# A change to a kernel

A Trainium2 kernel in raw Bass. Each change is traced through the code before it is run; then its result is given, and at the end why.

## The inputs

From the reference program:

~~~python
D_MODEL = 1024
BATCH = 1
SEQ = 256
DEPTH = 2
GRID_W = 64
N_HEADS = 16
HEAD_DIM = D_MODEL // N_HEADS
MAX_WIN_ROWS = 8
WIN_COLS = 16
COL_QBLOCK = 16
COL_BAND = COL_QBLOCK + WIN_COLS
NEG_INF = -1e30
CONV_WIDTH = 3
PEER_HEADS = 8
PEER_N_KEYS = 128
PEER_N_EXPERTS = PEER_N_KEYS * PEER_N_KEYS
PEER_TOPK = 16
PEER_KEY_DIM = 256
PEER_HALF_DIM = PEER_KEY_DIM // 2
PEER_TOK_CHUNK = 128
N_MIXERS = 2
RMS_EPS = 1e-6
HEAD_DIM_2 = 64
ROPE_THETA = 10000.0
NORM_EPS = 1e-6
Q_BLOCK = 128
NEG_INF_2 = -1e30
FORCE_SELECT = 1e9
NSA_HEADS = 8
NSA_KV_GROUPS = 2
NSA_HEADS_PER_GROUP = NSA_HEADS // NSA_KV_GROUPS
NSA_CMP_LEN = 32
NSA_CMP_STRIDE = 16
NSA_SEL_LEN = 64
NSA_SEL_TOPK = 16
NSA_WINDOW = 512
NSA_BRANCHES = 3
MOBA_HEADS = 8
MOBA_BLOCK = 256
MOBA_TOPK = 3
MEM_LEN = 256
MEM_HEADS = 4
RET_HEADS = 4
RET_QK_DIM = D_MODEL // RET_HEADS
RET_V_DIM = 2 * D_MODEL // RET_HEADS
RET_CHUNK = 128
NSA_Q_W = NSA_HEADS * HEAD_DIM_2
NSA_KV_W = NSA_KV_GROUPS * HEAD_DIM_2
def setup_inputs(seed=0):
    out = dict(first_inputs(seed))
    for name, value in second_inputs(seed + 1).items():
        if name != "x":
            out[name + "_2"] = value
    return out
def setup_inputs(seed=0):
    import zlib
    import numpy as np
    out = dict(_drawn_inputs(seed))
    spreads = {}
    factors = {'norm_ffn': 4.047,
     'l0_norm_g_2': 8.0,
     'l0_nsa_gate_b_2': 8.0,
     'l0_cmp_pe_k_2': 8.0,
     'l0_cmp_pe_v_2': 3.538,
     'l1_norm_g_2': 2.773,
     'l1_w_mem_kv_2': 3.07,
     'mem_norm_g_2': 8.0,
     'final_norm_g_2': 2.791}
    for name, (base, spread) in spreads.items():
        noise = np.random.default_rng([zlib.crc32(name.encode()), seed]).standard_normal(out[name].shape)
        drawn = base * np.exp(spread * noise) if base else spread * noise
        out[name] = jnp.asarray(drawn.astype(out[name].dtype))
    for name, factor in factors.items():
        out[name] = (out[name] * factor).astype(out[name].dtype)
    return out
~~~

## The kernel

This version passes the check below. Parts that the changes do not touch are left out, as marked.

~~~python
import math
from contextlib import ExitStack
import numpy as np
import concourse.bass as bass
from concourse import mybir
F32 = mybir.dt.float32
F32R = mybir.dt.float32r
BF16 = mybir.dt.bfloat16
U32 = mybir.dt.uint32
I32 = mybir.dt.int32
ALU = mybir.AluOpType
ACT = mybir.ActivationFunctionType
AX = mybir.AxisListType.X
P = 128
SEQ, D = 256, 1024
TT = SEQ // P
KT = D // P
# ... lines 18 to 22 left out
NA_HEADS, HEAD = 16, 64
PEER_HEADS, N_KEYS, TOPK = 8, 128, 16
# ... lines 25 to 65 left out
assert O_YT + ODD_OUT // P * SEQ <= O_T + 2 * SEQ and O_YT_LOW + ODD_OUT // P * SEQ <= E_TMP
UNIT = 1024
UKT = 2
RAW, SPLIT = 4, 2
# ... lines 70 to 73 left out
FIRST, SLOTS = 72, 54
EXP_TILES, SUM_TILES, CHOICE_TILES = (26, 54), (30, 59), (34, 62)
# ... lines 76 to 83 left out
def tiles_before(q):
    return FIRST + q * SLOTS // QUADS + 1
# ... lines 86 to 90 left out
        self.at = {}
# ... lines 92 to 94 left out
    def add(self, name, count=1, own=True, ring="all"):
# ... lines 96 to 167 left out
      for a in range(NA_HEADS) if at[a] == n]
def na_steps(n):
    return [k for k, (kind, a) in enumerate(NA) if {"S": NA_S, "T": NA_T, "O": NA_O}[kind][a] == n]
EVEN_T_TILES = (8, 7, 9, 0, 1, 10, 2, 3, 4, 5, 6)
EVEN_ROPED = (0, 2, 4, 6, 6, 8, 10, 10, 12, 12, 0)
for _n in range(37):
    if even_heads_at(_n):
        EVEN_PLAN.setdefault((_n // 4, _n % 4), []).insert(0, ("ev", _n))
for _s in range(MEM_HEADS + LAG["O"]):
    ODD_PLAN.setdefault((5 + (_s + 1) // 4, (_s + 1) % 4), []).append(("om", _s))
def build(nc, d, out):
    ctx = ExitStack()
    with ctx:
        def sb(name, shape, dt=F32):
            return ctx.enter_context(nc.sbuf_tensor(name, shape, dt))
        sems = {}
        def sem(name):
            if name not in sems:
                sems[name] = ctx.enter_context(nc.semaphore(name))
            return sems[name]
        place_at = [(nc.sbuf_base + 63) // 64 * 64]
        def place(name, shape, dt=F32, at=None):
            size = math.prod(shape[1:]) * (2 if dt == BF16 else 4)
            if at is None:
                at = place_at[0]
                place_at[0] += (size + 63) // 64 * 64
            place_of[name] = at
# ... lines 195 to 201 stand in the diff
        aux = place("aux", [P, 7456])
        ident = place("ident", [P, P])
        gains = place("gains", [P, len(NORMS), KT])
        small = place("small", [P, 64])
        convw = place("convw", [P, KT, 3])
        pos_i = place("pos_i", [P, TT], I32)
        gate_b = place("gate_b", [P, 24])
        pe_k = place("pe_k", [P, CMP_LEN])
        pe_v = place("pe_v", [P, CMP_LEN])
        w2k = place("w2k", [P, 2, HEAD])
        w2v = place("w2v", [P, HEAD])
        ret_stats = place("ret_stats", [P, RET_HEADS * TT, 2])
        bn = place("bn", [P, TT, 6])
        assert place_at[0] <= nc.sbuf_usable_end, (place_at[0], nc.sbuf_usable_end)
        def parts(name, words, tiles):
            size = tiles * SEQ
            return [place(f"{name}_{p}", [P, tiles, SEQ], F32R, place_of["arena"] + 4 * (words + k * size))
                    for k, p in enumerate("hl")]
        x_raw = parts("x_raw", 0, KT)
        na_out = parts("na_out", L_OT, KT)
        conv_out = parts("conv_out", C_YT, KT)
        mem_in_T = parts("mem_in", E_T, KT)
        ev_out = parts("ev_out", E_YT, EVEN_OUT // P)
        od_out = [place(f"od_out_{p}", [P, ODD_OUT // P, SEQ], F32R, place_of["arena"] + 4 * words)
                  for p, words in zip("hl", (O_YT, O_YT_LOW))]
        x_in = [xh, xl]
        at = place_of["aux"]
        lanes = place("lanes", [P, N_KEYS], BF16, at)
        at += 2 * N_KEYS
        weight_high = place("weight_high", [P, SEQ], F32, at)
        at += 4 * SEQ
        key_pairs = place("key_pairs", [P, SEQ, 2, 2], BF16, at)
        at += 2 * 4 * SEQ
        rest_pairs = place("rest_pairs", [P, 2, SEQ, 2], BF16, at)
        at += 2 * 4 * SEQ
        onehot = place("onehot", [P, RING, QUAD, 2, N_KEYS], BF16, at)
        at += 2 * RING * QUAD * 2 * N_KEYS
        first = place("first", [P, FIRSTS, 3, QUAD, N_KEYS], BF16, at)
        at += 2 * FIRSTS * 3 * QUAD * N_KEYS
        late = place("late", [P, 2, SEQ], F32, at)
        at += 4 * 2 * SEQ
        gh, gl = (place(n, [P, SPLIT, SEQ], F32R, at + k * 4 * SPLIT * SEQ) for k, n in enumerate(("gh", "gl")))
        assert at + 8 * SPLIT * SEQ <= place_of["ident"]
        banks = [ctx.enter_context(nc.psum_tensor(f"bank{b}", [P, 512], F32)) for b in range(8)]
        def view(off, *shape):
            n = math.prod(shape)
            names = "abcd"[:len(shape)]
            v = arena[:, off:off + n]
            if len(shape) == 1:
                return v
            return v.rearrange(f"p ({' '.join(names)}) -> p {' '.join(names)}",
                               **{c: s for c, s in zip(names[1:], shape[1:])})
        def aux_view(off, *shape):
            n = math.prod(shape)
            names = "abcd"[:len(shape)]
            v = aux[:, off:off + n]
            if len(shape) == 1:
                return v
            return v.rearrange(f"p ({' '.join(names)}) -> p {' '.join(names)}",
                               **{c: s for c, s in zip(names[1:], shape[1:])})
        J = Jobs()
        units = []
        first_unit, chunk_end = {}, {}
        def weight(name, w, cols, order=None, chunks=None, rows=None):
            first_unit[name], chunk_end[name] = len(units), []
            for c0, n in chunks or [(c * CHUNK, min(CHUNK, cols - c * CHUNK)) for c in order or range(-(-cols // CHUNK))]:
                for k0 in (g * UKT * P for g in rows or range(w.shape[0] // (UKT * P))):
                    units.append((w[k0:k0 + UKT * P, c0:c0 + n].rearrange("(k p) n -> p k n", p=P), UKT, n))
                chunk_end[name].append(len(units))
        def weight_in(name, w, order):
# ... lines 272 to 326 left out
        def add_jobs(name, chunks, plan):
            for c in range(chunks + 1):
                if c < chunks:
                    J.add(name, 2, own=False, ring="projection")
                for u in range(KT // UKT):
# ... lines 332 to 359 left out
        def bank(j):
            return banks[J.bank[j]]
        filled = [sem(f"bank{b}_filled") for b in range(8)]
        read = [sem(f"bank{b}_read") for b in range(8)]
        def wait_filled(eng, j):
            if j in unit_of:
                eng.wait_ge(units_used, unit_of[j])
# ... lines 367 to 370 left out
        counts = {}
        def count(name):
            counts[name] = counts.get(name, 0) + 1
            return counts[name]
        const_loaded = sem("const_loaded")
        N_CONST = 11
        norm_loaded = sem("identity_and_gains_loaded")
        x_loaded = [sem(f"x{t}_loaded") for t in range(TT)]
        half_done = sem("down_first_half_done")
        landed = [sem(f"raw{s}_landed") for s in range(RAW)]
        hi_ready, lo_ready = sem("unit_high_ready"), sem("unit_low_ready")
        units_used = sem("units_used")
        x_whole, x_high, x_low = sem("x_whole"), sem("x_high"), sem("x_low")
        extra_loaded = {n: sem(f"{n}_loaded") for n in ("bias0", "bias1", "bias2", "bias3", "keys", "cmpw", "decay", "gain", "mem", "masks", "lanes")}
        residual_ready = sem("residual_ready")
        RES = {n: i + 1 for i, n in enumerate(("wo", "peer0", "conv", "peer1", "between", "even", "odd"))}
        dve_step, act_step = sem("dve_step"), sem("act_step")
        squared, scale_ready = sem("norm_squared"), sem("norm_scale_ready")
        exponent = sem("exponent_set")
        summed, row_scale = sem("norm_summed"), sem("norm_row_scale")
        ret_shifted = sem("ret_variance_shifted")
        ret_var, ret_scale = sem("ret_variance"), sem("ret_scale")
        scores_shifted, weights_ready = sem("scores_shifted"), sem("weights_ready")
        top_ready, top_exp = sem("top_ready"), sem("top_exp")
        top_split = sem("choices_split")
        onehots, first_weighted = sem("onehots_ready"), sem("first_keys_weighted")
        rests_weighted = sem("first_keys_weighted_by_rests")
# ... lines 398 to 403 stand in the diff
        cmp_ready, cmp_exp_in, cmp_exp = sem("cmp_ready"), sem("cmp_exp_in"), sem("cmp_exp")
        tables = sem("rope_tables")
        stored_out = sem("output_stored")
        nsa_gate = sem("nsa_gate")
        silu_done = sem("silu_done")
        ret_ready = sem("ret_scores_ready")
        conv_ready = sem("conv_ready")
        final_ready, final_scaled, final_gained = sem("final_ready"), sem("final_scaled"), sem("final_gained")
        gate_in = sem("gate_in")
        first_bank = sem("last_unit_first_bank")
        angle_ready = sem("angle_ready")
        def unit_wait(base, i):
            return i * 4 + base
        def split_groups():
            order, n = {}, 0
            for name, count_ in (("norm_attn", 4), ("na_oT", 4), ("norm_peer0", 4), ("rescaled0", 4), ("norm_conv", 4), ("conv", 4),
                                 ("norm_peer1", 4), ("rescaled1", 4), ("norm_mem", 4), ("norm_even", 4), ("even_yT", 5),
                                 ("norm_odd", 4), ("odd_yT", 9)):
                order[name] = n
                n += count_
            return order
        XG = split_groups()
        s_buf = aux_view(0, 3, TT, SEQ)
        pT_buf = aux_view(1536, 2, 2 * TT, P)
        na_s, na_pT = aux_view(0, 6, TT, SEQ), aux_view(3072, 6, 2 * TT, P)
        ev_s, ev_pT = aux_view(0, 4, TT, SEQ), aux_view(5408, 4, 2 * TT, P)
        def scores_of(name, n):
# ... lines 431 to 449 left out
        acts = view(0, N_KEYS, SEQ)
# ... lines 451 to 478 left out
        na_q, na_k = view(L_QT, KT, SEQ), view(L_KT, KT, SEQ)
# ... lines 480 to 534 left out
        def _(sp):
            for t in range(TT):
                sp.dma_start(resid[:, t, :], d["x"][t * P:(t + 1) * P, :]).then_inc(x_loaded[t], 16)
            def load(n):
                src, kts, cols = units[n]
                if n >= RAW:
                    sp.wait_ge(lo_ready, n - RAW + 1)
                dst = raw[:, n % RAW, 0:kts * cols].rearrange("p (k n) -> p k n", k=kts)
                sp.dma_start(dst, src).then_inc(landed[n % RAW], 16)
            n = 0
            while n < len(units):
# ... lines 546 to 550 left out
                for name in ("w_upT", "w_down"):
                    with sp.Fori(0, N_KEYS // RAW) as i:
                        for k in range(RAW):
                            sp.wait_ge(lo_ready, unit_wait(n + k - RAW + 1, i))
                            src = d[name][bass.ds(i * RAW + (layer * N_KEYS + k), 1)]
# ... lines 556 to 566 left out
        def _(pool):
            def const(dst, src):
                pool.dma_start(dst, src).then_inc(const_loaded, 16)
# ... lines 570 to 586 left out
                    summed_up(pool.tensor_scalar(small[:, 4:6], small[:, 4:6], math.sqrt(D), None, ALU.mult))
                    pool.tensor_tensor(token, small[:, 4:6], small[:, 62:64], ALU.mult).then_inc(row_scale, 1)
                else:
                    pool.tensor_scalar(token, small[:, 4:6], math.sqrt(D), None, ALU.mult).then_inc(row_scale, 1)
            pool.memset(small[:, 58:60], -0.5).then_inc(exponent, 1)
            pool.wait_ge(exponent, 1)
            row_scales("attn")
            const(convw[:], d["conv_w"])
            const(pos_i[:], d["positions"])
            const(gate_b[:], d["gate_b"].partition_broadcast(P))
            const(pe_k[:], d["pe_k"])
            const(pe_v[:], d["pe_v"])
            for dup in range(2):
                const(w2k[dup * HEAD:(dup + 1) * HEAD, 0, :], d["w2_k"])
                const(w2k[dup * HEAD:(dup + 1) * HEAD, 1, :], d["w2_k"])
            const(w2v[0:HEAD, :], d["w2_v"])
            const(w2v[HEAD:P, :], d["w2_v"])
            for g in range(4):
                pool.wait_ge(units_used, 1 + 5 * g)
                pool.dma_start(na_bias[:, 4 * g:4 * g + 4], d["na_bias"][:, 4 * g:4 * g + 4])\
                    .then_inc(extra_loaded[f"bias{g}"], 16)
            def dump(name):
                if DEBUG:
                    pool.wait_ge(residual_ready, 4 * RES[name])
                    pool.dma_start(d["dbg"][RES[name] - 1], resid[:]).then_inc(sem("dbg"), 16)
            for layer, done in enumerate(("wo", "conv")):
                row_scales(f"peer{layer}")
                pool.dma_start(view(P_KEYS, HP, N_KEYS), d["keysT"][layer])\
# ... lines 615 to 620 stand in the diff
                    pool.dma_start(gain_bc, d["norm_final"].partition_broadcast(P)).then_inc(extra_loaded["gain"], 16)
                    pool.dma_start(inv_freq, d["c_inv_freq"].partition_broadcast(P)).then_inc(extra_loaded["masks"], 16)
                    pool.dma_start(causal, d["c_causal"]).then_inc(extra_loaded["masks"], 16)
                    pool.dma_start(cmp_mask, d["c_cmp_mask"]).then_inc(extra_loaded["masks"], 16)
                    pool.wait_ge(units_used, first_unit["down1"] + HALF)
                    for t in range(TT):
                        pool.dma_start(view(0, TT, D)[:, t, :], d["mem"][t * P:(t + 1) * P, :])\
                            .then_inc(extra_loaded["mem"], 16)
                    row_scales("mem")
                row_scales(("conv", "between")[layer])
                dump(("peer0", "peer1")[layer])
            row_scales("even")
            for kv in "kv":
                pool.dma_start(w1[kv], d[f"w1_{kv}"]).then_inc(extra_loaded["cmpw"], 16)
            dump("between")
            row_scales("odd")
            pool.dma_start(decay, d["c_decay"]).then_inc(extra_loaded["decay"], 16)
            pool.dma_start(gain_bc, d["final_norm"].partition_broadcast(P)).then_inc(extra_loaded["gain"], 16)
            dump("even")
            for n in range(TT * RET_HEADS):
                pool.wait_ge(ret_var, n + 1)
                if n:
                    pool.wait_ge(ret_scale, n)
                pool.tensor_scalar(small[:, 4:5], ret_stats[:, n, 1:2], EPS, None, ALU.add).then_inc(ret_shifted, 1)
                pool.wait_ge(ret_shifted, n + 1)
                pool.tensor_tensor(small[:, 30 + n:31 + n], small[:, 4:5], small[:, 58:59], ALU.pow)\
                    .then_inc(ret_scale, 1)
# ... lines 648 to 650 left out
        def _(pe):
            at = [0]
            def take(name, k):
                j = J.of(name, k)
                assert j == at[0], (name, k, j, at[0])
# ... lines 656 to 695 left out
            def project(name, forms, lhs, tiles=KT, k=0, after=lambda u: None, ready=None, by_bank=False):
                for form in forms:
                    js = [take(name, k), take(name, k + 1)]
                    k += 2
                    for k0 in range(0, tiles, UKT):
# ... lines 701 to 704 left out
                        w = [t[:, n % SPLIT, 0:UKT * cols].rearrange("p (k n) -> p k n", k=UKT) for t in (wh, wl)]
                        if by_bank and k0 + UKT == tiles:
                            pe.wait_ge(hi_ready, n + 1)
                            pe.wait_ge(lo_ready, n + 1)
                            for b in range(2):
                                for part, xp in ((0, 0), (0, 1), (1, 0)):
                                    for kk in range(UKT):
                                        last = pe.matmul(bank(js[b])[:, 0:cols], lhsT=lhs[xp][:, k0 + kk, b * P:(b + 1) * P],
                                                         rhs=w[part][:, kk, :], start=False, stop=part == 1 and kk == UKT - 1,
                                                         skip_group_check=True)
                                if b == 0:
                                    last.then_inc(first_bank, 1)
                            last.then_inc(units_used, 1)
                            unit[0] += 1
                            continue
                        for part in range(2):
                            pe.wait_ge((hi_ready, lo_ready)[part], n + 1)
                            for kk in range(UKT):
                                kt = k0 + kk
                                for xp in range(2 - part):
                                    x = lhs[xp]
                                    flags = {"start": kt == 0 and part == 0 and xp == 0,
                                             "stop": kt == tiles - 1 and part == 1, "skip_group_check": True}
# ... lines 728 to 743 left out
                        last.then_inc(units_used, 1)
                        unit[0] += 1
                        after(k0 // UKT)
            def project_in(name, lhs, order, after, ready):
                js = [take(name, k) for k in range(4)]
                tiles = max(u for c, u in order) * UKT + UKT
                for i, (c, u) in enumerate(order):
                    n = unit[0]
                    ready(u * UKT)
                    w = [t[:, n % SPLIT, :].rearrange("p (k n) -> p k n", k=UKT) for t in (wh, wl)]
                    for part in range(2):
                        pe.wait_ge((hi_ready, lo_ready)[part], n + 1)
                        for kk in range(UKT):
                            kt = u * UKT + kk
                            for xp in range(2 - part):
                                for b in range(2):
                                    last = pe.matmul(bank(js[2 * c + b])[:, :], lhsT=lhs[xp][:, kt, b * P:(b + 1) * P],
                                                     rhs=w[part][:, kk, :], start=kt == 0 and part == 0 and xp == 0,
                                                     stop=kt == tiles - 1 and part == 1, skip_group_check=True)
                    last.then_inc(units_used, 1)
# ... lines 764 to 786 left out
                                                 lhsT=turned_of(name, base + a)[:, weight_tiles(family).index((kt, t)), :],
                                                 rhs=v[kt], start=(kt == 0), stop=(kt == n - 1))
                    done(last, j)
            def peer(layer):
                for c in range(4):
                    def after(u):
                        if 4 * c + u == 0:
                            turn(f"peer{layer}", ("wo", "conv")[layer], (2, 3))
                        elif 4 * c + u == ROWS_AFTER:
                            turn_rows(f"rows{layer}", f"peer{layer}")
                    project(f"query{layer}", "T", x_raw, k=2 * c, after=after, ready=norm_parts(f"peer{layer}"))
                qT = view(P_QT, HP, SEQ)
                keys = view(P_KEYS, HP, N_KEYS)
                pe.wait_ge(extra_loaded["keys"], 16 * (layer + 1))
                for k in range(8):
                    t, q = k // 4, k % 4
                    j = take(f"scores{layer}", k)
                    for i in range(2):
                        wait_read(pe, J.of(f"query{layer}", 2 * q + i))
                    for i in range(4):
                        last = pe.matmul(bank(j)[:, i * P:(i + 1) * P], lhsT=qT[:, 4 * q + i, t * P:(t + 1) * P],
                                         rhs=keys[:, 4 * q + i, :], start=True, stop=True)
                    done(last, j)
                u0, d0 = first_unit[f"up{layer}"], first_unit[f"down{layer}"]
                for k in range(4, 8):
                    wait_read(pe, J.of(f"query{layer}", k))
                split_ready(f"rescaled{layer}", 4)
                q0 = QUADS * layer
# ... lines 815 to 822 stand in the diff
                            for xp in range(2 - part):
                                last = pe.matmul(banks[b][:, 0:SEQ], lhsT=w[part][:, k, :], rhs=x_in[xp][:, k, :],
                                                 start=(k == 0 and part == 0 and xp == 0), stop=(k == KT - 1 and part == 1))
                    last.then_inc(units_used, 1)
                def down(t, i=0, start=False, stop=False):
                    n = d0 + t
                    g = [x[:, t % SPLIT, :] for x in (gh, gl)]
                    for part in range(2):
                        pe.wait_ge((hi_ready, lo_ready)[part], unit_wait(n + 1, i))
                        w = (wh, wl)[part][:, n % SPLIT, :]
                        for gp in range(2 - part):
                            if part == 0:
                                pe.wait_ge((g_high, g_low)[gp], unit_wait(N_KEYS * layer + t + 1, i))
                            for m in range(TT):
                                for h in range(2):
                                    last = pe.matmul(banks[4 + 2 * m + h][:, :], lhsT=g[gp][:, m * P:(m + 1) * P],
                                                     rhs=w[:, h * 512:(h + 1) * 512],
                                                     start=start and part == 0 and gp == 0, stop=stop and part == 1)
                    last.then_inc(units_used, 1)
                def router(q):
                    pe.wait_ge(first_weighted, q0 + q + 1)
                    pe.wait_ge(rests_weighted, q0 + q + 1)
                    if q >= OUTS:
                        pe.wait_ge(weighted, q0 + q - OUTS + 1)
                    for c in range(QUAD):
                        for p in range(3):
                            last = pe.matmul(banks[2 + q % OUTS][:, c * N_KEYS:(c + 1) * N_KEYS],
                                             lhsT=onehot[:, q % RING, c, 1, :], rhs=first[:, q % FIRSTS, p, c, :],
# ... lines 851 to 861 left out
                for k in range(2):
                    with pe.Fori(0, (CHOICE_TILES[k] - at) // 4) as i:
# ... lines 864 to 867 left out
                with pe.Fori(0, (FIRST - 2 - at) // 4) as i:
                    for t in range(at, at + 4):
                        up(t, i)
                for t in range(FIRST - 2, FIRST):
                    up(t)
                for k in range(N_KEYS - FIRST):
                    up(FIRST + k)
# ... lines 875 to 878 left out
                with pe.Fori(1, HALF // 4) as i:
                    for k in range(4):
                        down(k, i)
                if layer == 1:
                    with pe.Fori(HALF // 4, 3 * HALF // 8) as i:
# ... lines 884 to 886 left out
                with pe.Fori((3 * HALF // 8) if layer else HALF // 4, N_KEYS // 4 - 1) as i:
# ... lines 888 to 892 left out
                for h in range(2):
                    for t in pair:
                        g = [x[:, t % SPLIT, :] for x in (gh, gl)]
                        for part in range(2):
                            if h == 0:
                                pe.wait_ge((hi_ready, lo_ready)[part], d0 + t + 1)
                            w = (wh, wl)[part][:, (d0 + t) % SPLIT, :]
                            for gp in range(2 - part):
                                if h == 0 and part == 0:
                                    pe.wait_ge((g_high, g_low)[gp], N_KEYS * layer + t + 1)
                                for m in range(TT):
                                    last = pe.matmul(banks[4 + 2 * m + h][:, :], lhsT=g[gp][:, m * P:(m + 1) * P],
                                                     rhs=w[:, h * 512:(h + 1) * 512], start=False, stop=part == 1 and t == pair[1])
                        if h == 1:
                            last.then_inc(units_used, 1)
# ... lines 908 to 1106 left out
            assert at[0] == len(J.bank)
        @block.scalar
        def _(act):
# ... lines 1110 to 1112 left out
            def evac(dst, j, src=None, func=ACT.Copy, scale=1.0):
                wait_filled(act, j)
                act.activation(dst, bank(j)[:, :] if src is None else src, func, scale=scale).then_inc(read[J.bank[j]], 1)
                wait_read(act, j)
            issued = [0]
            def high(n, i=0):
                kts, cols = (1, UNIT) if units[n] is None else units[n][1:]
                act.wait_ge(landed[n % RAW], i * 16 + 16 * (n // RAW + 1))
                if n >= SPLIT:
                    act.wait_ge(units_used, unit_wait(n - SPLIT + 1, i))
                act.activation(wh[:, n % SPLIT, 0:kts * cols], raw[:, n % RAW, 0:kts * cols], ACT.Copy)\
                    .then_inc(hi_ready, 1)
            def highs(end, ahead=SPLIT):
                while issued[0] < min(end + ahead, len(units)):
                    high(issued[0])
                    issued[0] += 1
            def split_x(name, dst, count_=4, whole=None, some=None):
                for g in range(count_) if some is None else some:
                    n = XG[name] + g
                    if whole is None:
                        j = J.of(name, g)
                        wait_filled(act, j)
                        act.activation(dst[0][:, 2 * g:2 * g + 2, :].rearrange("p a b -> p (a b)"), bank(j)[:, :],
                                       ACT.Copy).then_inc(x_high, 1)
                    else:
                        act.wait_ge(x_whole, whole(g)[0])
                        act.activation(whole(g)[1], whole(g)[2], ACT.Copy).then_inc(x_high, 1)
            def norm_split(name, dst=x_in, some=None):
                t0 = SPLITS.index(name) * 4
                def whole(g):
                    t, k0 = g % 2, (g // 2) * 4
                    return (t0 + g + 1, dst[0][:, k0:k0 + 4, t * P:(t + 1) * P],
                            x_tmp[:, g].rearrange("p (k q) -> p k q", k=4))
                split_x(name if name.startswith("rescaled") else f"norm_{name}", dst, whole=whole, some=some)
# ... lines 1147 to 1154 left out
            def turnover(name, after, turned, end, dst):
                highs(turned)
                norm_split(name, dst, (0, 1))
# ... lines 1158 to 1162 left out
                norm_split(name, dst, (2, 3))
# ... lines 1164 to 1179 left out
                            row = scores_of(name, n)[:, t, 0:key_tiles(family, t) * P]
                            ins = act.activation(row, row, ACT.Exp,
                                                 bias=small[:, 8 + (n % 4) * 2 + t:9 + (n % 4) * 2 + t],
                                                 accum_out=sums_of(name, n)[:, t:t + 1])
                            if t == 0:
                                step(ins)
                        ins.then_inc(weights_ready, 1)
                        act.wait_ge(weights_ready, n + 1)
                    elif kind == "T":
                        j, w = J.of(name, order.index(("T", a))), len(weight_tiles(family)) * P
                        evac(turned_of(name, n).rearrange("p a b -> p (a b)")[:, 0:w], j, bank(j)[:, 0:w])
            def peer(layer):
                qT = view(P_QT, HP, SEQ)
                query = first_unit[f"query{layer}"]
                for k in range(8):
                    if k == 4:
                        norm_split(f"rescaled{layer}", some=(0, 1))
                        highs(query + ROWS_AFTER + 2)
                        highs(query + ROWS_AFTER + 3)
                        norm_split(f"rescaled{layer}", some=(2, 3))
                    highs(unit_of[J.of(f"query{layer}", k)])
                    evac(qT[:, 2 * k:2 * k + 2, :].rearrange("p a b -> p (a b)"), J.of(f"query{layer}", k))
                sc = view(P_SC, TT, HP, N_KEYS)
                act.wait_ge(row_scale, ROW_SCALES.index(f"peer{layer}") + 1)
                for k in range(8):
                    t, q = k // 4, k % 4
                    evac(sc[:, t, 4 * q:4 * q + 4, :].rearrange("p a b -> p (a b)"), J.of(f"scores{layer}", k),
# ... lines 1207 to 1225 stand in the diff
                    act.activation(g, g, ACT.Exp).then_inc(top_exp, 1)
                at = 0
# ... lines 1228 to 1236 stand in the diff
                    n = QUAD * quads_before(t)
                    act.wait_ge(units_used, u0 + t + 1)
                    if t >= FIRST + 3:
                        act.wait_ge(late_weighted, late0 + t - FIRST - 2)
                    if n:
                        ins = act.activation(late[:, t % 2, 0:n], banks[t % 2][:, 0:n], ACT.Gelu)
                    if n < SEQ:
                        ins = act.activation(acts[:, t, n:SEQ], banks[t % 2][:, n:SEQ], ACT.Gelu)
                    ins.then_inc(gelu_done, 1)
                def weigh_first(q):
                    act.wait_ge(onehots, q0 + q + 1)
                    if q >= FIRSTS:
                        act.wait_ge(products, q0 + q - FIRSTS + 1)
                    for c in range(QUAD):
                        c0 = q * QUAD + c
                        ins = act.activation(first[:, q % FIRSTS, 0, c, :], onehot[:, q % RING, c, 0, :], ACT.Copy,
                                             scale=weight_high[:, c0:c0 + 1])
                    ins.then_inc(first_weighted, 1)
                def hold(q):
                    n = tiles_before(q)
                    act.wait_ge(products, q0 + q + 1)
                    act.activation(acts[:, n:N_KEYS, q * QUAD:(q + 1) * QUAD],
                                   banks[2 + q % OUTS].rearrange("p (c i) -> p i c", c=QUAD)[:, n:N_KEYS, :], ACT.Copy)\
                        .then_inc(held, 1)
                def gated_high(t, i=0):
                    if t >= SPLIT or not isinstance(i, int):
                        act.wait_ge(units_used, unit_wait(d0 + t - SPLIT + 1, i))
                    src = acts[:, bass.ds(i * 4 + t, 1), :].rearrange("p a b -> p (a b)")
                    act.activation(gh[:, t % SPLIT, :], src, ACT.Copy).then_inc(g_high, 1)
                for q in quads_in(0):
                    weigh_first(q)
                for k in range(N_KEYS - FIRST):
                    late_gelu(FIRST + k)
                    if FIRST + k == N_KEYS - 2:
# ... lines 1271 to 1274 left out
                    high(u0 + FIRST + k + SPLIT)
# ... lines 1276 to 1278 left out
                act.wait_ge(late_weighted, late0 + N_KEYS - FIRST - 1)
                def gated_tiles(t0, t1):
                    with act.Fori(0, (t1 - t0) // 4) as i:
                        for k in range(t0, t0 + 4):
                            high(d0 + k, i)
                            gated_high(k, i)
                    for t in range(t1 - (t1 - t0) % 4, t1):
                        high(d0 + t)
                        gated_high(t)
                if layer == 0:
                    gated_tiles(SPLIT, N_KEYS)
                else:
                    gated_tiles(SPLIT, TRIG + 42)
# ... lines 1292 to 1377 left out
            cT = view(C_C, KT, SEQ)
            for h in range(2):
# ... lines 1380 to 1384 left out
                for g in range(2 * h, 2 * h + 2):
                    act.wait_ge(conv_ready, g + 1)
                    act.activation(conv_out[0][:, 2 * g:2 * g + 2], view(C_Y, KT, SEQ)[:, 2 * g:2 * g + 2], ACT.Copy)\
# ... lines 1388 to 1412 left out
            for c in range(len(EVEN_COLS) + 1):
                for u in range(KT // UKT):
                    if c < len(EVEN_COLS):
                        highs(first_unit["even_in"] + KT // UKT * c + u + 1)
                        if u == KT // UKT - 1:
# ... lines 1418 to 1426 left out
            for c, cols in enumerate(ODD_CHUNKS):
                for u in range(KT // UKT):
                    highs(first_unit["odd_in"] + KT // UKT * c + u + 1)
                    if u == KT // UKT - 1:
# ... lines 1431 to 1444 left out
            for t in range(TT):
                act.activation(final[:, t, CHUNK:D], final[:, t, CHUNK:D], ACT.Copy, scale=small[:, 6 + t:7 + t])\
                    .then_inc(final_scaled, 1)
        @block.vector
        def _(dve):
# ... lines 1450 to 1460 left out
            def low(n, i=0):
                kts, cols = (1, UNIT) if units[n] is None else units[n][1:]
                dve.wait_ge(hi_ready, unit_wait(n + 1, i))
                tt(wl[:, n % SPLIT, 0:kts * cols], raw[:, n % RAW, 0:kts * cols],
                   wh[:, n % SPLIT, 0:kts * cols].bitcast(F32), ALU.subtract).then_inc(lo_ready, 1)
            def lows(end, ahead=SPLIT):
# ... lines 1467 to 1469 left out
            def split_low(name, dst, count_, some=None):
                for g in range(count_) if some is None else some:
                    n, j = XG[name] + g, J.of(name, g)
                    dve.wait_ge(x_high, n + 1)
                    hi = dst[0][:, 2 * g:2 * g + 2, :].rearrange("p a b -> p (a b)")
                    lo = dst[1][:, 2 * g:2 * g + 2, :].rearrange("p a b -> p (a b)")
# ... lines 1476 to 1494 left out
            def lower(name, g, dst):
# ... lines 1496 to 1498 left out
                tell(tt(dst[1][:, k0:k0 + 4, t * P:(t + 1) * P], turned(g),
                        dst[0][:, k0:k0 + 4, t * P:(t + 1) * P].bitcast(F32), ALU.subtract), x_low, x0 + g + 1)
# ... lines 1501 to 1507 left out
            def turnover(name, out_name, start, turn, end, dst):
# ... lines 1509 to 1513 left out
                for g in range(2):
                    lower(name, g, dst)
# ... lines 1516 to 1520 left out
                for g in range(2, 4):
                    lower(name, g, dst)
            def norm_parts(name, then=None, dst=x_in):
                whole(name, 0)
                whole(name, 1)
                lower(name, 0, dst)
                whole(name, 2)
                lower(name, 1, dst)
# ... lines 1529 to 1531 left out
                lower(name, 2, dst)
                lower(name, 3, dst)
# ... lines 1534 to 1589 left out
            def peer(layer):
                u0, d0 = first_unit[f"up{layer}"], first_unit[f"down{layer}"]
# ... lines 1592 to 1600 left out
                lows(u0)
                sc = view(P_SC, TT, HP, N_KEYS)
                spent, tile, turned_to = [0], [SPLIT], [0]
                def advance():
                    low(u0 + tile[0])
                    tile[0] += 1
                    spent[0] = 0
                    for t in range(TT):
                        if tile[0] == SUM_TILES[t]:
                            assert turned_to[0] > t
# ... lines 1611 to 1618 left out
                def between(ns):
                    spent[0] += ns
                    if spent[0] >= LOW_EVERY and tile[0] < FIRST - 2:
# ... lines 1622 to 1640 left out
                assert off[0] + P // 2 <= ARENA
                rounded = place(f"rounded{layer}", [P, P], BF16, place_of["arena"] + 4 * off[0])
                keys_at = place_of["arena"] + 4 * P_KEYS
                pick = place(f"pick{layer}", [P, HK, TOPK], BF16, keys_at)
                places = place(f"places{layer}", [P, 2, HK, 2], BF16, keys_at + 2 * HK * TOPK)
                key_of = place(f"key_of{layer}", [P, PEER_HEADS, 2, TOPK], BF16, keys_at + 2 * HK * TOPK + 8 * HK)
                assert 2 * HK * TOPK + 8 * HK + 2 * HP * TOPK <= 4 * HP * N_KEYS
# ... lines 1648 to 1741 left out
                while tile[0] < FIRST - 1:
# ... lines 1743 to 1761 left out
                def weigh(q):
                    n = tiles_before(q)
                    dve.wait_ge(held, q0 + q + 1)
                    dve.wait_ge(gelu_done, N_KEYS * layer + n)
                    a = acts[:, 0:n, q * QUAD:(q + 1) * QUAD]
                    tt(a, banks[2 + q % OUTS].rearrange("p (c i) -> p i c", c=QUAD)[:, 0:n, :], a, ALU.mult)\
                        .then_inc(weighted, 1)
                def late_weigh(t):
                    n = QUAD * quads_before(t)
                    dve.wait_ge(gelu_done, N_KEYS * layer + t + 1)
                    dve.wait_ge(held, q0 + quads_before(t))
                    a = acts[:, t, 0:n]
                    tt(a, late[:, t % 2, 0:n], a, ALU.mult).then_inc(late_weighted, 1)
                def gated_low(t, i=0):
                    dve.wait_ge(g_high, unit_wait(N_KEYS * layer + t + 1, i))
                    src = acts[:, bass.ds(i * 4 + t, 1), :].rearrange("p a b -> p (a b)")
                    tt(gl[:, t % SPLIT, :], src, gh[:, t % SPLIT, :].bitcast(F32), ALU.subtract).then_inc(g_low, 1)
                for q in quads_in(0):
                    build(q)
                low(u0 + FIRST - 1)
                low(u0 + FIRST)
                for k in range(N_KEYS - FIRST):
                    for q in quads_in(k + 1):
                        build(q)
                    low(u0 + FIRST + k + 1)
                    if k:
                        for q in quads_in(k - 1):
                            weigh(q)
                        if k > 1:
                            late_weigh(FIRST + k - 1)
                gated_low(0)
                late_weigh(N_KEYS - 1)
                def gated_tiles(t0, t1):
                    with dve.Fori(0, (t1 - t0) // 4) as i:
# ... lines 1796 to 1803 left out
                else:
# ... lines 1805 to 1827 left out
                    norm_parts("mem", dst=mem_in_T)
                    gated_tiles(MEM_SPLIT, N_KEYS)
                issued[0] = d0 + N_KEYS
                def add_down(c, t):
                    if c == 0:
                        dve.wait_ge(half_done, layer + 1)
                    else:
                        dve.wait_ge(units_used, d0 + N_KEYS)
                    r = resid[:, t, c * CHUNK:(c + 1) * CHUNK]
                    updated(tt(r, banks[4 + 2 * t + c][:, :], r, ALU.add))
# ... lines 1838 to 1903 left out
            u = view(C_U, KT, SEQ + 2)
            step(dve.memset(u[:, :, 0:1], 0.0))
            step(dve.memset(u[:, :, SEQ + 1:SEQ + 2], 0.0))
            cT, y = view(C_C, KT, SEQ), view(C_Y, KT, SEQ)
# ... lines 1908 to 1911 left out
            for h in range(2):
# ... lines 1913 to 1924 left out
                for i in range(4):
# ... lines 1926 to 1929 left out
                    lows(first_unit["conv_in"] + KT // UKT * (3 * h + 2) + i + 1)
# ... lines 1931 to 1968 left out
            def rope(dst, src, heads, hd, f0, dups=1):
# ... lines 1970 to 2096 left out
            def ev_finish(a, j, r):
# ... lines 2098 to 2103 left out
                for t in range(TT):
                    o = bank(j)[:, t * HEAD:(t + 1) * HEAD]
                    if name in ("nsa_s", "nsa_w"):
                        dst = nsa_o[:, t, h * HEAD:(h + 1) * HEAD]
                        ins = stt(dst, o, r[:, t:t + 1], dst, ALU.mult, ALU.add)
                    elif name == "moba":
                        ins = ts(moba_o[:, t, h * HEAD:(h + 1) * HEAD], o, r[:, t:t + 1], None, ALU.mult)
                    else:
                        z = EVEN["ez"] + h * HEAD
                        dst = ev_proj[:, t, z:z + HEAD]
                        ins = stt(dst, o, r[:, t:t + 1], dst, ALU.mult, ALU.mult)
                read_out(ins, j)
            for c in range(len(EVEN_COLS) + 1):
                for u in range(KT // UKT):
                    even_heads(c, u)
                    if c < len(EVEN_COLS):
                        lows(first_unit["even_in"] + KT // UKT * c + u + 1)
# ... lines 2121 to 2123 left out
            def om_finish(a, j, r):
                if a == 0:
                    dve.wait_ge(silu_done, 4)
                for t in range(TT):
                    z = ODD["ez"] + a * HEAD
                    dst = od_proj[:, t, z:z + HEAD]
                    ins = stt(dst, bank(j)[:, t * HEAD:(t + 1) * HEAD], r[:, t:t + 1], dst, ALU.mult, ALU.mult)
                read_out(ins, j)
            def odd_steps(c, u):
                for kind, k in ODD_PLAN.get((c, u), ()):
                    if kind == "rope":
# ... lines 2135 to 2137 left out
                        dst = (o_q, o_k)[k // 4][:, t, hh * 512:(hh + 1) * 512]
                        rope(None, (t, [as_heads(dst, RET_QK)], od_proj[:, t, a:a + 512]), 2, RET_QK, ROPE)
# ... lines 2140 to 2180 left out
            for c in range(len(ODD_CHUNKS)):
                for u in range(KT // UKT):
                    odd_heads(c, u)
                    lows(first_unit["odd_in"] + KT // UKT * c + u + 1)
# ... lines 2185 to 2232 left out
def kernel(**inputs):
# ... lines 2234 to 2238 left out
    arrays = {
        "x": i["x"][0], "mem": i["mem_2"][0],
        "positions": i["positions_2"].reshape(TT, P).T,
        "gains": gains.reshape(len(NORMS), KT, P).transpose(2, 0, 1),
# ... lines 2243 to 2246 left out
        "conv_w": i["conv_w_conv"][0].reshape(3, KT, P).transpose(2, 1, 0),
        "peer_w_query": i["peer_w_query"],
        "keysT": i["peer_sub_keys"].reshape(2, HP, N_KEYS, P).transpose(0, 3, 1, 2),
        "w_upT": i["peer_w_up"].reshape(2 * N_KEYS, N_KEYS, KT, P).transpose(0, 3, 2, 1).reshape(2 * N_KEYS, P, KT * N_KEYS),
# ... lines 2251 to 2272 left out
~~~

## The check

Each version is built for the chip and then run in the instruction-level simulator with its race detector on. The run must end, and the outputs must be finite and agree with the reference within bounds. A version can fail by a data race, a semaphore race, a deadlock, NaN or inf, wrong values, a read of memory that it has not written, or a refusal by the build. The simulator fills memory that was never written with NaN and refuses most reads of bytes that still belong to an earlier tile.

## Change 1, to the kernel above

~~~diff
--- before.py
+++ after.py
@@ -195,7 +195,8 @@
             return nc.alloc_sbuf_tensor_at(name, list(shape), dt, offset=at)
         place_of = {}
         resid = place("resid", [P, TT, D])
-        xh, xl = place("xh", [P, KT, SEQ], F32R), place("xl", [P, KT, SEQ], F32R)
+        x_both = place("x_both", [P, 2, KT, SEQ], F32R)
+        xh, xl = x_both[:, 0], x_both[:, 1]
         raw = place("raw", [P, RAW, UNIT])
         wh, wl = place("wh", [P, SPLIT, UNIT], F32R), place("wl", [P, SPLIT, UNIT], F32R)
         arena = place("arena", [P, ARENA])
@@ -398,6 +399,7 @@
         products, weighted = sem("router_products"), sem("experts_weighted")
         held, late_weighted = sem("router_weights_held"), sem("late_experts_weighted")
         gelu_done = sem("gelu_done")
+        up_copied, up_summed = sem("up_halves_copied"), sem("up_halves_summed")
         g_high, g_low = sem("gated_high"), sem("gated_low")
         y_ready = sem("gated_y_ready")
         roped = sem("roped")
@@ -615,6 +617,11 @@
                     .then_inc(extra_loaded["keys"], 16)
                 pool.wait_ge(x_low, XG[f"rescaled{layer}"] + 4)
                 pool.dma_start(lanes[:], d["c_lanes"].partition_broadcast(P)).then_inc(extra_loaded["lanes"], 16)
+                with pool.Fori(0, FIRST // 4) as i:
+                    for t in range(4):
+                        pool.wait_ge(up_copied, unit_wait(FIRST * layer + t + 1, i))
+                        pool.tensor_tensor(acts[:, bass.ds(i * 4 + t, 1), :].rearrange("p a b -> p (a b)"), late[:, 0], late[:, 1], ALU.add)\
+                            .then_inc(up_summed, 1)
                 dump(done)
                 if layer == 1:
                     pool.wait_ge(weighted, QUADS * (layer + 1))
@@ -815,8 +822,21 @@
                 def up(t, i=0):
                     n, b = u0 + t, t % 2
                     w = [x[:, n % SPLIT, :].rearrange("p (k e) -> p k e", k=KT) for x in (wh, wl)]
-                    if t >= 2 or not isinstance(i, int):
-                        pe.wait_ge(gelu_done, unit_wait(N_KEYS * layer + t - 1, i))
+                    if t >= FIRST + 2:
+                        pe.wait_ge(gelu_done, N_KEYS * layer + t - 1)
+                    elif t >= 2 or not isinstance(i, int):
+                        pe.wait_ge(up_copied, unit_wait(FIRST * layer + t - 1, i))
+                    if t < FIRST:
+                        pe.wait_ge(hi_ready, unit_wait(n + 1, i))
+                        for k in range(KT):
+                            pe.matmul(banks[b].rearrange("p (a b) -> p a b", a=2), lhsT=w[0][:, k, :], rhs=x_both[:, :, k, :],
+                                      start=k == 0, stop=False, skip_group_check=True)
+                        pe.wait_ge(lo_ready, unit_wait(n + 1, i))
+                        for k in range(KT):
+                            last = pe.matmul(banks[b][:, 0:SEQ], lhsT=w[1][:, k, :], rhs=xh[:, k, :], start=False, stop=k == KT - 1,
+                                             skip_group_check=True)
+                        last.then_inc(units_used, 1)
+                        return
                     for part in range(2):
                         pe.wait_ge((hi_ready, lo_ready)[part], unit_wait(n + 1, i))
                         for k in range(KT):
@@ -1207,19 +1227,24 @@
                          scale=token[:, t:t + 1])
                 u0, d0 = first_unit[f"up{layer}"], first_unit[f"down{layer}"]
                 assert issued[0] == u0 + SPLIT
+                def copy_halves(t, i=0):
+                    act.wait_ge(units_used, unit_wait(u0 + t + 1, i))
+                    act.activation(late[:].rearrange("p a b -> p (a b)"), banks[t % 2][:, :], ACT.Copy).then_inc(up_copied, 1)
                 def gelu(t, i=0):
-                    act.wait_ge(units_used, unit_wait(u0 + t + 1, i))
+                    act.wait_ge(up_summed, unit_wait(FIRST * layer + t + 1, i))
                     dst = acts[:, bass.ds(i * 4 + t, 1), :].rearrange("p a b -> p (a b)")
-                    act.activation(dst, banks[t % 2][:, 0:SEQ], ACT.Gelu).then_inc(gelu_done, 1)
+                    act.activation(dst, dst, ACT.Gelu).then_inc(gelu_done, 1)
                 def tiles(t0, t1):
                     first = t0 + (t1 - t0) % 4
                     for t in range(t0, first):
+                        copy_halves(t)
+                        high(u0 + t + SPLIT)
                         gelu(t)
-                        high(u0 + t + SPLIT)
                     with act.Fori(0, (t1 - first) // 4) as i:
                         for k in range(first, first + 4):
+                            copy_halves(k, i)
+                            high(u0 + k + SPLIT, i)
                             gelu(k, i)
-                            high(u0 + k + SPLIT, i)
                 def exponent(t):
                     act.wait_ge(top_ready, 4 * layer + 2 * t + 1)
                     g = top_out(t, 2)
@@ -1228,9 +1253,7 @@
                 for t in range(TT):
                     tiles(at, EXP_TILES[t])
                     exponent(t)
-                    high(u0 + EXP_TILES[t] + SPLIT)
-                    gelu(EXP_TILES[t])
-                    at = EXP_TILES[t] + 1
+                    at = EXP_TILES[t]
                 tiles(at, FIRST)
                 q0, late0 = QUADS * layer, (N_KEYS - FIRST - 1) * layer
                 def late_gelu(t):
~~~

### Trace

1. The hunks, in order.
- Hunk 1: `xh`, `xl` become the two halves of one F32R tensor `x_both` of shape [P, 2, KT, SEQ].
- Hunk 2: two new semaphores, `up_copied` and `up_summed`.
- Hunk 3: a GpSimd loop over tiles 0..71 waits on `up_copied`, adds `late[:, 0]` and `late[:, 1]` into row t of `acts`, and increments `up_summed`.
- Hunk 4: `up(t)` for t < `FIRST` (72) writes the whole bank t % 2 from `x_both`, adds the low-weight part into columns 0:256, and waits on `up_copied`. Tiles from 74 keep the `gelu_done` wait.
- Hunk 5: new `copy_halves` copies bank t % 2 into `late`. `gelu` works in place on `acts` after `up_summed`. The ScalarE order becomes copy, `high`, `gelu`.
- Hunk 6: after `exponent(t)`, tile `EXP_TILES[t]` goes through the next `tiles` call.

2. Space and operands. `x_both` is 2·8·256·4 = 16384 bytes, the same as the two 8192-byte tensors it replaces. The moving operand `x_both[:, :, k, :]` is 2 × 256 elements inside one partition, and the output is 512 fp32 columns. The Trainium skill, "PSUM — Partial Sum Buffer", allows one matmul one bank of 512 fp32 columns, so this fits exactly. The GpSimd add touches only SBUF (`late`, `acts`), in fp32. The ScalarE copy reads PSUM and writes SBUF. Each operand is legal.

3. Accumulation in `up`. `start=k == 0` covers all 512 columns at k = 0. Later matmuls use `start=False`. Columns 0:256 hold wh·xh + wl·xh and columns 256:512 hold wh·xl. Their sum equals the three old terms, so the arithmetic is unchanged.

4. Counts. ScalarE runs `tiles(0, 26)`: first = 2, tiles 0 and 1, then 6 trips to 25. `tiles(26, 54)` makes 7 trips. `tiles(54, 72)`: first = 56, tiles 54 and 55, then 4 trips to 71. That gives 72 copies, 72 `gelu` and 72 `high` calls, each tile once. GpSimd makes 18 × 4 = 72 adds and waits for `up_copied` ≥ 72·layer + tile + 1. Layer 0 ends at 72, and layer 1 starts by waiting for 73. `gelu_done` still receives 72 + 56 = 128 per layer. The totals agree.

5. Bank reuse on TensorE. `up(2)` waits for `up_copied` ≥ 1, the copy of tile 0 out of bank 0. `up(40)` waits for 39, the copy of tile 38, also bank 0. `up(72)` waits for 71 (tile 70) and `up(73)` for 72 (tile 71). `up(74)` waits for `gelu_done` ≥ 73, which is `late_gelu(72)` reading bank 0. Every bank is rewritten only after its reader has signalled.

6. Does copy t + 1 overwrite `late` while GpSimd still reads it for tile t? `late` is a single buffer here. ScalarE runs `copy_halves(t)`, `high`, then `gelu(t)`, whose line `act.wait_ge(up_summed, unit_wait(FIRST * layer + t + 1, i))` passes only after add t has completed. `copy_halves(t + 1)` follows that wait, so the overwrite is ordered after the read. Copy t + 1 is also after copy t, through `up_copied` → add t → `up_summed`. `late_gelu(72)` writes `late[:, 0]` after `gelu(71)` has waited for add 71. The late reads of layer 0 precede `add_down` on VectorE and so lie far ahead of layer 1's first copy.

7. Who owns `late` under that name before the first copy? It aliases `aux` at byte offset 256 + 1024 + 2048 + 2048 plus the `onehot` and `first` sizes, whose constants are left out. The old first write was `late_gelu(72)`; the new one is at tile 0. Both are writes by ScalarE, after attention's use of `aux` (`na_s`, `na_pT`) has ended with the `wo` projection, which `up(0)` follows on TensorE. The copy writes all 512 words before GpSimd reads them. Lines 480 to 534, which define `top_out`, are left out.

8. Row t of `acts` now has a new first writer, GpSimd. The old writer was `gelu(t)`, after `units_used` ≥ u0 + t + 1 and ScalarE's earlier waits. The add waits on `up_copied`, raised by a ScalarE instruction at the same place with that same wait. Everything ScalarE had waited for passes on to GpSimd. Rows 0..71 span arena words 0..18431; `x_raw` there was read by the query matmuls, which precede `up(0)`. One difference remains: the completion of earlier ScalarE accesses to the arena. `evac` ends with `wait_read(act, j)`, which covers its writes to `qT` and `sc`. The in-place `gelu` reads after `up_summed`, and VectorE's `weigh` reads after `gelu_done`, so both reads are ordered.

9. Can the GpSimd loop block? Before it stand `row_scales`, the keys DMA, the `x_low` wait and the `lanes` DMA; none needs an up tile. After it stand `dump(done)`, the wait on `weighted` and the later `row_scales`, all needed only after tile 71. The loop itself needs only ScalarE copies.

10. Does the moved `exponent` create a cycle? It waits on `top_ready` from VectorE, after `tiles(0, 26)`. By then `high(u0 + 27)` has been issued, in both versions, since the old code also ran `exponent(0)` before `high(u0 + 28)`. VectorE's `low` calls ahead of `top_ready` therefore see the same `hi_ready` values. `high(u0 + t + 2)` waits for `units_used` ≥ u0 + t + 1, already met by `copy_halves(t)`. TensorE's `up(27)` needs `up_copied` ≥ 26, raised before `exponent(0)`, just as `gelu_done` was. With tile 26 after the exponent, `up(28)` needs copy 26, matching the old need for `gelu(26)`. The removed lines carried no wait that is lost, because `high(u0 + 28)` and `gelu(26)` reappear in `tiles(26, 54)`.

11. TensorE's other work between up tiles (lines 851 to 867) is left out. In the printed lines, banks 0 and 1 gain writes to columns 256:512, while `router` uses banks 2 onward and `down` banks 4 to 7. The scores banks were drained by ScalarE's `evac` calls. Bank 0 was already written by `up(0)` with `start` set, and the same page of the Trainium skill requires guarding by bank, so the wider write needs no further wait.

12. Semaphore races. `up_copied` has one incrementing instruction per tile, each issued after the previous copy has completed (step 6). `up_summed` likewise: add t + 1 waits on copy t + 1, which follows add t. `gelu_done` increments come from ScalarE only, which that page calls a strict FIFO queue. For t = 0 and 1, `up` takes integer `i` and skips the wait, as before. Each wait value has a single increment that can meet it.

13. Weighing. No certain fault was found: counts agree, banks are guarded and no cycle appears. The riskiest new access is the ScalarE overwrite of the single `late` buffer that GpSimd reads, closed by `act.wait_ge(up_summed, ...)` in the preceding `gelu`. Behind it rank an ordering gap around `acts` or `late` in left-out lines, and a refusal of the three-dimensional F32R matmul. The forecast is a pass.

Verdict before the run: it passes the check (chance of passing: 70 in 100).

### Result

The version passed the check. It also gave the right result on a Trainium2 chip.

## Why change 1 passed

A near version read memory that it had not written, or went out of bounds:

~~~text
RuntimeError: Attempt to read data for sbuf tensor x_both_81 (id: 38) accessed memory that's potentially conflicting with
  - xh_50 (line 195, 
~~~

From that version to this one:

~~~diff
--- before.py
+++ after.py
@@ -196,5 +196,6 @@
         place_of = {}
         resid = place("resid", [P, TT, D])
-        xh, xl = place("xh", [P, KT, SEQ], F32R), place("xl", [P, KT, SEQ], F32R)
+        x_both = place("x_both", [P, 2, KT, SEQ], F32R)
+        xh, xl = x_both[:, 0], x_both[:, 1]
         raw = place("raw", [P, RAW, UNIT])
         wh, wl = place("wh", [P, SPLIT, UNIT], F32R), place("wl", [P, SPLIT, UNIT], F32R)
@@ -226,6 +227,4 @@
                   for p, words in zip("hl", (O_YT, O_YT_LOW))]
         x_in = [xh, xl]
-        assert place_of["xl"] == place_of["xh"] + 4 * KT * SEQ
-        x_both = place("x_both", [P, 2, KT, SEQ], F32R, place_of["xh"])
         at = place_of["aux"]
         lanes = place("lanes", [P, N_KEYS], BF16, at)
@@ -242,5 +241,4 @@
         at += 2 * FIRSTS * 3 * QUAD * N_KEYS
         late = place("late", [P, 2, SEQ], F32, at)
-        halves = place("halves", [P, 2, SEQ], F32, at)
         at += 4 * 2 * SEQ
         gh, gl = (place(n, [P, SPLIT, SEQ], F32R, at + k * 4 * SPLIT * SEQ) for k, n in enumerate(("gh", "gl")))
@@ -623,5 +621,5 @@
                     for t in range(4):
                         pool.wait_ge(up_copied, unit_wait(FIRST * layer + t + 1, i))
-                        pool.tensor_tensor(acts[:, bass.ds(i * 4 + t, 1), :].rearrange("p a b -> p (a b)"), halves[:, 0], halves[:, 1], ALU.add)\
+                        pool.tensor_tensor(acts[:, bass.ds(i * 4 + t, 1), :].rearrange("p a b -> p (a b)"), late[:, 0], late[:, 1], ALU.add)\
                             .then_inc(up_summed, 1)
                 dump(done)
@@ -1232,5 +1230,5 @@
                 def copy_halves(t, i=0):
                     act.wait_ge(units_used, unit_wait(u0 + t + 1, i))
-                    act.activation(halves[:].rearrange("p a b -> p (a b)"), banks[t % 2][:, :], ACT.Copy).then_inc(up_copied, 1)
+                    act.activation(late[:].rearrange("p a b -> p (a b)"), banks[t % 2][:, :], ACT.Copy).then_inc(up_copied, 1)
                 def gelu(t, i=0):
                     act.wait_ge(up_summed, unit_wait(FIRST * layer + t + 1, i))
~~~

The most fragile place is the new read `rhs=x_both[:, :, k, :]` in `up`, which takes the high and low parts in one matmul. The line that keeps it right is `xh, xl = x_both[:, 0], x_both[:, 1]`. With it, `x_in = [xh, xl]` holds views of one tensor. ScalarE's `norm_split` writes `dst[0]` and VectorE's `lower` writes `dst[1]`, so both halves, 8192 bytes each per partition, are written under the name that `up` reads.

The near version placed `xh` and `xl` as tensors of their own and laid a third over them with `place("x_both", [P, 2, KT, SEQ], F32R, place_of["xh"])`. The writes went to `xh` and `xl`, and nothing printed writes `x_both`. The message names that pair: a read of `x_both_81` conflicting with `xh_50`. It does not name the instruction, which is likely the same matmul in `up`.

The rule comes from the message and the check's description: most reads are refused when their bytes still belong to another tensor, even at the intended address. The near version's `assert` shows that its addresses matched, so a chip would likely have read the right bytes (not run).

The second risk is the overwrite of `late` while GpSimd adds from it. It is closed by `act.wait_ge(up_summed, ...)` in `gelu`, ahead of the next `copy_halves`; a version without that wait was not run.

The trace in hindsight. The forecast was right. Step 6 decided the ordering, and the counts of steps 4 and 5 recount correctly: 26 + 28 + 18 = 72 tiles, with waits 1, 39, 71, 72 and 73. Steps 6 and 7 are false in one detail: `late_gelu(72)` does not write `late`. VectorE calls `late_weigh` only for tiles 73 to 127, `tiles_before(q)` is at least 73, and the first wait on `late_weighted` is at tile 75, so `n` must be 0 at tile 72 and the old first write was `late_gelu(73)` into `late[:, 1]`. The ordering argument stands, since that write also follows `gelu(71)`.

The trace missed the risk that the near version shows. Step 2 checked `x_both` for size and legality, but never asked under which name its bytes are written.

Steps 7, 8, 9 and 11 rested partly on left-out lines. Step 12's "takes integer `i` and skips the wait" was a guess, since the calls for tiles 0 and 1 are left out. The result settles both doubts of step 13: the build accepted the F32R matmul, and the race detector reported no gap around `acts` or `late`.

To carry over. When a change makes one instruction read two adjacent SBUF tensors through a new joint name, check that the writers write through views of that joint tensor. The simulator refuses most reads through a separately placed alias over bytes written under other names, even when the addresses match.
